# A change to a kernel

A Trainium2 kernel in Tile. Each change is traced through the code before it is run; then its result is given, and at the end why.

## The inputs

From the reference program:

~~~python
D_MODEL = 1024
BATCH = 1
SEQ = 512
DEPTH = 1
GRID_W = 64
CTX_LEN = 256
M_HEADS = 8
M_QK_DIM = 64
M_V_DIM = 128
M_QK = M_HEADS * M_QK_DIM
M_V = M_HEADS * M_V_DIM
M_CHUNK = 64
H_HEADS = 8
H_K_DIM = 128
H_V_DIM = 128
H_K = H_HEADS * H_K_DIM
H_V = H_HEADS * H_V_DIM
H_CHUNK = 16
FFN_HIDDEN = 2816
N_MOD = 9
EPS = 1e-6
PROJ_SIZES = (M_QK, M_QK, M_V, M_V, 2 * M_HEADS, 2 * M_HEADS,
              H_K, 2 * H_K, H_V, H_V, D_MODEL, D_MODEL)
ATTN_HEADS = 8
KV_HEADS = 2
HEAD_DIM = 64
Q_PER_KV = ATTN_HEADS // KV_HEADS
ATTN_WIDTH = ATTN_HEADS * HEAD_DIM
KV_WIDTH = KV_HEADS * HEAD_DIM
SSM_WIDTH = D_MODEL - ATTN_WIDTH
SSM_GROUP = 16
SSM_GROUPS = SSM_WIDTH // SSM_GROUP
SSM_STATE = 64
CMP_BLOCK = 32
CMP_STRIDE = 16
CMP_HIDDEN = 256
SEL_BLOCK = 64
SEL_TOPN = 16
WINDOW = 512
Q_BLOCK = 128
FORCE_SCORE = 1.0e4
ROPE_THETA = 10000.0
FFN_DIM = 2816
CONV_WIDTH = 3
NORM_EPS = 1e-6
IN_WIDTH = ATTN_WIDTH + 6 * KV_WIDTH + 3 * ATTN_HEADS + SSM_WIDTH
def setup_inputs(seed=0):
    out = dict(first_inputs(seed))
    for name, value in second_inputs(seed + 1).items():
        if name != "x":
            out[name + "_2"] = value
    return out
def setup_inputs(seed=0):
    import zlib
    import numpy as np
    out = dict(_drawn_inputs(seed))
    spreads = {}
    factors = {'lam_re_2': 200.0,
     'lam_im_2': 32.24,
     'log_step_2': 38.008,
     'b_re_2': 36.68,
     'b_im_2': 38.072,
     'c_re_2': 37.624,
     'c_im_2': 37.152}
    for name, (base, spread) in spreads.items():
        noise = np.random.default_rng([zlib.crc32(name.encode()), seed]).standard_normal(out[name].shape)
        drawn = base * np.exp(spread * noise) if base else spread * noise
        out[name] = jnp.asarray(drawn.astype(out[name].dtype))
    for name, factor in factors.items():
        out[name] = (out[name] * factor).astype(out[name].dtype)
    return out
~~~

## The kernel

This version passes the check below. Parts that the changes do not touch are left out, as marked.

~~~python
from contextlib import ExitStack, contextmanager
import numpy as np
import concourse.bass as bass
import concourse.tile as tile
from concourse import mybir
from concourse.masks import make_identity
F32 = mybir.dt.float32
F32R = mybir.dt.float32r
BF16 = mybir.dt.bfloat16
I32 = mybir.dt.int32
U8 = mybir.dt.uint8
AF = mybir.ActivationFunctionType
# ... lines 13 to 22 left out
def _vec_items(i):
    yield "cv", np.concatenate([_cols(i["c"]), _cols(i["c_ctx"]), _cols(i["c_2"])], 1)
    yield "ada_b", _cols(i["ada_b"])
    yield "ada_b2", _cols(i["b_ada_2"])
    b = i["mix_b_in"][0]
    yield "b_mix", _cols(np.concatenate([b[0:1024], b[2048:3072], b[3104:6176], b[7200:10272]]))
    z = np.zeros(24, np.float32)
    yield "b_if", _cols(np.concatenate([b[3072:3080], z, b[3080:3088], z, b[3088:3096], z, b[3096:3104], z]))
    yield "lbl", np.concatenate([_cols(i["hgrn_lb_logits"][d, j]) for j in (0, 1) for d in (0, 1)], 1)
    yield "g_mn", _cols(i["mlstm_norm"])
    yield "g_hn", _cols(i["hgrn_norm"])
    cw = i["conv_w_2"][0]
    yield "cw", np.concatenate([_cols(cw[t]) for t in range(3)], 1)
    yield "cb", _cols(i["conv_b_2"])
    yield "g_attn", _cols(i["attn_norm_g_2"])
    yield "g_ssm", _cols(i["ssm_norm_g_2"])
    yield "b_glu", _cols(i["b_glu_2"])
    yield "pe_k", _cols(i["pe_k_2"])
    yield "pe_v", _cols(i["pe_v_2"])
    yield "lam_re", _cols(i["lam_re_2"])
    yield "lam_im", _cols(i["lam_im_2"])
    yield "lstep", np.repeat(i["log_step_2"].reshape(16, 2), 64, axis=1).T
    yield "g_ffn1", _cols(i["ffn1_norm"])
    yield "g_mix", _cols(i["mix_norm"])
    yield "g_ffn2", _cols(i["ffn2_norm"])
    yield "g_final", _cols(i["final_norm"])
    yield "g_n1", _cols(i["norm1_g_2"])
    yield "g_n2", _cols(i["norm2_g_2"])
    yield "g_nf", _cols(i["normf_g_2"])
def _layout(i):
# ... lines 53 to 57 left out
    out["vec"] = np.concatenate([a for _, a in items], 1)
# ... lines 59 to 76 left out
    out["ada_r"] = rows(i["ada_w"][0][:, 2 * D :])
    out["ada_r2"] = rows(i["w_ada_2"][0])
# ... lines 79 to 125 left out
class Net:
    bg = None
    kinds = {}
    def __init__(self, tc, ins, offs):
        self.tc, self.nc, self.ins, self.offs = tc, tc.nc, ins, offs
        self.uid = 0
        self.bgs = ExitStack()
    def nm(self, p):
        self.uid += 1
        return f"{p}_{self.uid}"
# ... lines 136 to 138 left out
    def pool(self, **k):
        if k.get("space") != bass.MemoryType.DRAM:
            k["reuse_waits"] = "tile"
        return self.tc.tile_pool(**k)
    def setup(self, es):
        nc, tc = self.nc, self.tc
        self.cp = cp = es.enter_context(self.pool(name="const", bufs=1))
        self.wp = es.enter_context(self.pool(name="wts", bufs=3))
        self.xp = es.enter_context(self.pool(name="xres", bufs=1))
        self.hp = es.enter_context(self.pool(name="hp", bufs=8))
        self.pp = es.enter_context(self.pool(name="psum", bufs=1, space=PSUM))
        self.dp = es.enter_context(self.pool(name="spill", bufs=1, space=bass.MemoryType.DRAM))
        self.vec = cp.tile(list(self.ins["vec"].shape), F32, name="vec")
        nc.sync.dma_start(self.vec, self.ins["vec"])
# ... lines 153 to 162 left out
        self.mod2 = cp.tile([128, 6, KT], F32, name="mod2")
# ... lines 164 to 170 left out
    def split_w(self, raw, shape, pool=None):
# ... lines 172 to 176 left out
        nc.vector.tensor_tensor(lo, raw, hi.bitcast(F32), ALU.subtract)
# ... lines 178 to 220 left out
    def ada_product(self, w, outs, bias, chunk, b, tag):
# ... lines 222 to 225 left out
        row = self.adp.tile([2, 256], F32, tag="arow", name=self.nm("arow"), bufs=1)
# ... lines 227 to 233 left out
    def c_rows(self, ids):
        nc = self.nc
        t = self.adp.tile([128, len(ids), D], F32, tag="crow", name=self.nm("crow"), bufs=1)
        for i, ci in enumerate(ids):
            nc.sync.dma_start(t[:, i], self.ins["c_rows"][ci].partition_broadcast(128))
        nc.scalar.activation(t, t, AF.Silu)
        return t
    def ada_steps(self, src, bias, ids, jobs, done=None):
        nc = self.nc
        cr = self.c_rows(ids)
        todo = [(c, b0 + b, b, outs) for c, b0, outs in jobs for b in range(4)]
        def load(i):
            if i < len(todo):
                w = self.adp.tile([128, 2, D], F32, tag="araw", name=self.nm("araw"), bufs=2)
                nc.sync.dma_start(w, src[todo[i][1]])
                return w
        w = load(0)
        for i, (c, _, b, outs) in enumerate(todo):
            nxt = load(i + 1)
            for n, o in enumerate(outs):
                for h in range(2):
                    k = 2 * b + h
# ... lines 256 to 262 stand in the diff
                if done:
                    done(c)
            w = nxt
    @contextmanager
    def rank(self, n):
# ... lines 268 to 276 stand in the diff
        self.bg = None
        self.bgs.close()
    def ssq(self, width, pool=None, tag="tok"):
        acc, rs = [(pool or self.hp).tile([128, T], F32, tag=tag, name=self.nm(n)) for n in ("ssum", "rs")]
        return dict(acc=acc, rs=rs, width=width)
    def ssq_add(self, st, src, sl, k, eng=None, scale=1.0):
        nc = self.nc
        acc = st["acc"][:, sl]
        with self.rank(-100):
# ... lines 286 to 316 left out
    def new_xm(self, es):
        self.xmt = self.xm_tiles(T, "xm", es.enter_context(self.pool(name="xmx", bufs=1, side="right")))
# ... lines 319 to 323 left out
    def norm_tile(self, xm, x, rs, a, sh, k, sl, pool=False):
# ... lines 325 to 328 left out
        if pool:
# ... lines 330 to 332 left out
            nc.vector.tensor_tensor(lo, t, hi.bitcast(F32), ALU.subtract)
        else:
            nc.vector.scalar_tensor_tensor(t, x, ak, rs[:, sl], ALU.mult, ALU.mult)
            nc.scalar.activation(hi, t, AF.Identity, bias=sk)
            nc.vector.scalar_tensor_tensor(lo, t, sk, hi.bitcast(F32), ALU.add, ALU.subtract)
# ... lines 338 to 344 left out
    HALVES = (slice(0, TC), slice(TC, T))
    def ffn(self, segs, w_in, w_out, act=None, group0=None, tail=None, nlast=2):
        nc = self.nc
        NG = 11
        def act_in(j, ps, hs):
            for si, (xm, wd, _, _) in enumerate(segs):
                if act is not None:
                    sa = act(ps[si][0], ps[si][1], j)
                else:
                    sa = self.tp.tile([128, T], F32, tag="sq", name=self.nm("sa"), bufs=4)[:, :wd]
                    nc.scalar.activation(sa, ps[si][0], AF.Silu)
                    nc.vector.tensor_tensor(sa, sa, ps[si][1], ALU.mult)
# ... lines 357 to 371 stand in the diff
                ps = self.in_psum(segs)
                if j == 0:
                    for si, (xm, wd, _, _) in enumerate(segs):
                        for sl in self.HALVES[: wd // TC]:
                            for k in range(KT):
                                xh, xl = [a[:, sl] for a in xm[k]]
                                for ai in range(2):
                                    p, (wh, wl) = ps[si][ai][:, sl], ws[ai][k]
                                    nc.tensor.matmul(p, wh, xh, start=k == 0, stop=False)
                                    nc.tensor.matmul(p, wl, xh, start=False, stop=False)
                            for k in range(KT):
                                for ai in range(2):
                                    nc.tensor.matmul(ps[si][ai][:, sl], ws[ai][k][0], xm[k][1][:, sl], start=False,
                                                     stop=k == KT - 1)
                else:
                    for ai in range(2):
# ... lines 388 to 395 stand in the diff
            w = lambda n: [(wh[:, n * 128 : n * 128 + 128], wl[:, n * 128 : n * 128 + 128]) for wh, wl in ww]
            for n2 in range(0, KT, 2):
                for si, (_, wd, res, gt) in enumerate(segs):
                    po = None
                    for n in (n2, n2 + 1):
                        if wd == T or n == n2:
                            po = self.bank("o", [128, 2, 256] if wd < T else [128, 512])
# ... lines 403 to 415 stand in the diff
                for si in reversed(range(len(segs))):
                    _, wd, res, gt = segs[si]
                    for sl in self.HALVES[: wd // TC]:
                        xs = [(a[:, sl], b[:, sl]) for a, b in hs[si]]
                        for n in range(KT):
                            p = self.bank("au"[n % 2])[:, :TC]
                            c = slice(n * 128, n * 128 + 128)
                            self.mm3(p, [(a[:, c], b[:, c]) for a, b in ww], xs)
                            r = res[n][:, sl]
                            nc.vector.scalar_tensor_tensor(r, p, gt[:, n : n + 1], r, ALU.mult, ALU.add)
                            tail(si, n, sl)
        hs = []
        for gi in range(NG):
            if gi == NG - 1:
# ... lines 430 to 437 stand in the diff
    def in_psum(self, segs):
        ps = []
        for seg in segs:
            if seg[1] == T:
                ps.append([self.bank(tg) for tg in "au"])
            else:
                pc = self.bank("c", [128, 2, 256])
                ps.append([pc[:, 0], pc[:, 1], pc.rearrange("p a t -> p (a t)")])
        return ps
    def block1_ffn1(self):
        nc, tc = self.nc, self.tc
        with ExitStack() as es:
            pool = lambda **k: es.enter_context(self.pool(**k))
            self.kinds = dict(u="a", c="p", o="t")
            self.tp = pool(name="tmp", bufs=2, side="right")
            segs = [(self.xm, T, None, None), (self.cm, TC, None, None)]
            with self.pool(name="start", bufs=4) as sp, self.pool(name="adas", bufs=2, side="right") as self.adp:
                group0 = self.ffn1_start(self.xmt, self.cmt, segs, sp)
            self.adp = self.bgs.enter_context(self.pool(name="ada", bufs=2, side="right"))
            self.gate_bounds()
            self.hhp = pool(name="hid", bufs=6)
            hx = self.cp.tile([128, 2, KT], F32, name="hgate1")
            mx, mc = self.modx, self.modc
            def done(c):
                if c == 2:
# ... lines 463 to 469 stand in the diff
                    st[si] = self.ssq(D)
                self.ssq_add(st[si], (self.xk, self.hr)[si][n][:, sl], sl, n, nc.vector if sl.start else nc.gpsimd)
                if n == KT - 1:
                    ps = self.bank("o")
                    self.ssq_rstd(st[si], sl, ps)
            self.ffn([(segs[0][0], T, self.xk, hx[:, 0]), (segs[1][0], TC, self.hr, hx[:, 1])],
                     self.ins["ffn1_in"], self.ins["ffn1_out"], group0=group0, tail=tail, nlast=3)
            g = self.v("g_mix")
            self.norm_mod(self.cmt, self.hr, st[1]["rs"], self.coef(g, mc[:, 4]), mc[:, 3], self.HALVES[:1])
            self.norm_mod(self.xmt, self.xk, st[0]["rs"], self.coef(g, mx[:, 4]), mx[:, 3], self.HALVES)
    def ffn1_start(self, xm, cm, segs, sp):
        nc = self.nc
        aw, g = self.ins["ada_w"], self.v("g_ffn1")
        self.xk = [self.xr[:, k] for k in range(KT)]
        araw, wraw = {}, {}
        def ld(b):
            for c in (1, 0):
                p = (self.adp, 2) if b == 0 else (sp, 5)
                araw[c, b] = p[0].tile([128, KT, 256], F32, tag="araw", name=self.nm("araw"), bufs=p[1])
                nc.sync.dma_start(araw[c, b], aw[c * 4 + b])
        def ldw(b):
            wraw[b] = self.load_w(self.ins["ffn1_in"][0:4][:, :, 2 * b : 2 * b + 2].rearrange("j p k m -> p j k m"), [4, 2, 128])
        for k in range(0, KT, 4):
            nc.sync.dma_start(self.xr[:, k : k + 4], self.ins["x"][k : k + 4].rearrange("k p t -> p k t"))
# ... lines 494 to 502 left out
        for k in range(0, KT, 2):
            nc.sync.dma_start(hr[k // 2], self.ins["ctx"][k : k + 2].rearrange("k p t -> p k t"))
# ... lines 505 to 511 left out
        full, half = slice(0, T), slice(0, TC)
# ... lines 513 to 517 left out
        ps = [self.in_psum(segs) for _ in range(2)]
# ... lines 519 to 536 left out
        def ctx(b):
            for c in [c for c in (1, 0) if (c, b) in cacc]:
                self.ada_finish([cacc[c, b]], [self.modc[:, c]], "ada_b", c, b, "o")
            s2 = slice(2 * b, 2 * b + 2)
# ... lines 541 to 544 left out
        for b in range(4):
            rest = [c for c in (1, 0) if (c, b) not in on_pe]
            for c in (1, 0):
                if c not in rest:
                    self.ada_product(araw[c, b], [self.modx[:, c], self.modc[:, c]], "ada_b", c, b, "o")
            accs = [self.ada_dot(araw[c, b], 0) for c in rest]
            for c, acc in zip(rest, accs):
                self.ada_finish([acc], [self.modx[:, c]], "ada_b", c, b, "o")
            ws[b] = self.split_w(wraw[b], [4, 2, 128])
            s2 = slice(2 * b, 2 * b + 2)
# ... lines 555 to 557 left out
            for c in rest:
                cacc[c, b] = self.ada_dot2(araw[c, b], 1, self.adp)
# ... lines 560 to 573 left out
    def mix_consts_in(self, tp):
# ... lines 575 to 591 left out
        nc.vector.tensor_tensor(self.m8, e16, e8, ALU.subtract)
# ... lines 593 to 595 left out
        nc.vector.tensor_tensor(self.mU, e8, self.mL, ALU.subtract)
# ... lines 597 to 602 left out
    def gate_bounds(self):
# ... lines 604 to 608 left out
        for j in range(2):
            nc.vector.tensor_tensor(e[:, j], l[:, j], m, ALU.subtract)
# ... lines 611 to 624 left out
    def mix_w(self, j):
        h, l = self.weights(self.ins["mix_fm"][j], [KT, 128])
        return [(h[:, k], l[:, k]) for k in range(KT)]
    def proj(self, w, seg, halves=False, tag="p"):
# ... lines 629 to 631 left out
        for sl in self.HALVES if halves else (slice(0, wd),):
            self.mm3(ps[:, sl], w, [[a[:, sl] for a in x] for x in xs], int(halves))
        return ps
    def vproj(self, src, bias, pool, tag, ones_col, nbs=range(4), bufs=6):
        nc = self.nc
        wd = 130 if ones_col else 128
        v = [pool.tile([128, 2 * len(nbs), wd], F32, tag=tag, name=self.nm("v"), bufs=bufs) for _ in range(6)]
# ... lines 639 to 655 left out
        for ni, nb in enumerate(nbs):
            bt = self.tp.tile([128, 256], F32, tag="vb", name=self.nm("vb"))
            nc.sync.dma_start(bt, self.ins["mix_vb"][bias, nb * 256 : nb * 256 + 256].partition_broadcast(128))
# ... lines 659 to 674 left out
    def hgrn_dir(self, h, d, q):
# ... lines 676 to 692 left out
        G = w.tile([128, 64, 9], F32, tag="w9", bufs=1, name=self.nm("G"))
# ... lines 694 to 717 left out
        lo, hi = slice(0, 4), slice(4, 8)
# ... lines 719 to 758 left out
    def hgrn_head(self, h, v):
# ... lines 760 to 771 left out
        X, Z, Y1, Y2 = [self.bank("a") for _ in range(4)]
        flat = [[D2[d][i].rearrange("p b e -> p (b e)") for i in range(2)] for d in range(2)]
        for Y, (qf, kf) in ((Y1, flat[0]), (Y2, flat[1])):
            for c in range(4):
                cs = slice(c * 128, c * 128 + 128)
                mm(Y[:, cs], kf[:, cs], qf[:, cs], start=True, stop=True)
        (Qf, Kf, pf, sf, _, _), (Qb, Kb, pb, sb, _, _) = D2
        for lv, dst, hb in ((3, X, 128), (2, X, 64), (1, X, 32), (0, Z, 128)):
# ... lines 780 to 791 left out
            for c in range(4):
                for b in range(128 // hb):
                    bs = slice(c * 128 + b * hb, c * 128 + b * hb + hb)
# ... lines 795 to 836 left out
        po = self.bank("o", [128, 4, 128])
        for c in range(4):
            cs = slice(c * 128, c * 128 + 128)
            mm(po[:, c], at[:, cs], v[c][:, h], start=True, stop=False)
            mm(po[:, c], QE[0][:, cs], S[0][:, c], start=False, stop=False)
            mm(po[:, c], QE[1][:, cs], S[1][:, 3 - c], start=False, stop=True)
        o = self.hp.tile([128, 4, 128], F32, tag="tok", name=self.nm("hh"))
        for c in range(4):
            nc.scalar.activation(o[:, c], po[:, c], AF.Square, accum_out=self.ssh[:, c, h : h + 1])
        nc.scalar.activation(o, po, AF.Copy)
        return o
    def block1_hgrn(self):
        tc, nc = self.tc, self.nc
        with self.pool(name="vh", bufs=1) as vp:
            with self.pool(name="xperm", bufs=16) as self.wk:
                v = self.vproj(self.ins["mix_hv"], 1, vp, "hv", False)
            with self.pool(name="wk", bufs=2) as self.wk:
                self.hh = [self.hgrn_head(h, v) for h in range(8)]
    def mlstm_rows(self, rp):
# ... lines 856 to 860 left out
        I_, Fg = row("gi"), row("gf")
# ... lines 862 to 871 left out
        nc.vector.scalar_tensor_tensor(Fg, Fg, 0.0, e, ALU.min, ALU.subtract)
# ... lines 873 to 879 left out
        nc.vector.tensor_tensor(a, I_, b, ALU.subtract)
# ... lines 881 to 888 left out
        for c in range(4):
            cs = slice(c * 128, c * 128 + 128)
            nc.vector.tensor_tensor_scan(M[:, cs], a[:, cs], a[:, cs], m_[:, c : c + 1], ALU.max, ALU.max)
            l = slice(c * 128 + 127, c * 128 + 128)
# ... lines 893 to 897 left out
        nc.vector.tensor_tensor(dec, m_[:, 0:4], ML, ALU.subtract)
        nc.scalar.activation(dec, dec, AF.Exp)
        wi, ws = [self.hp.tile([128, T], F32, tag="tok", name=self.nm("wis"))[:NR] for _ in range(2)]
        fl = Fg[:, :T]
        for c in range(4):
            cs = slice(c * 128, c * 128 + 128)
# ... lines 904 to 930 left out
        for d in range(2):
# ... lines 932 to 934 left out
            nc.vector.tensor_tensor(self.MS[64 + 32 * d : 72 + 32 * d], src, hi.bitcast(F32), ALU.subtract)
# ... lines 936 to 974 left out
    def mlstm_half(self, hf):
# ... lines 976 to 992 left out
        v = self.vproj(self.ins["mix_mv"], 0, w, "mv", True, (2 * hf, 2 * hf + 1))
# ... lines 994 to 1001 left out
        for d in range(2):
            order = (0, 1, 2) if d == 0 else (3, 2, 1)
            hs = slice(hf * 4, hf * 4 + 4)
# ... lines 1005 to 1011 left out
            for p in range(2):
                p0 = self.bank("t", [128, 130])
                p1 = self.bank("o", [128, 3, 130])
                for hh in range(2):
                    h4 = p * 2 + hh
                    rs = slice(hh * 64, hh * 64 + 64)
# ... lines 1018 to 1027 left out
        for h4 in range(4):
            h = hf * 4 + h4
            p, bs = h4 // 2, slice(h4 % 2 * 64, h4 % 2 * 64 + 64)
            P = self.bank("P")
            for c in range(4):
                cs = slice(c * 128, c * 128 + 128)
                mm(P[:, cs], k[p][bs, cs], q[p][bs, cs], start=True, stop=True)
            H = w.tile([128, 4, 2, 130], F32, tag="H", name=self.nm("H"))
            for d in range(2):
# ... lines 1037 to 1040 left out
                for c in range(4):
                    cs = slice(c * 128, c * 128 + 128)
                    nc.scalar.activation(A[:, cs], B[:, cs], AF.Exp, bias=self.TS[:, d, c, 0, h : h + 1], scale=-1.0)
                nc.vector.tensor_tensor(A, A, P, ALU.mult)
                for c in range(4):
                    cs = slice(c * 128, c * 128 + 128)
                    po = self.bank("tp"[c % 2], [128, 2, 130])
                    mm(po[:, 1], q[p][bs, cs], C[p, d][bs, c if d == 0 else 3 - c], start=True, stop=True)
                    mm(po[:, 0], A[:, cs], v[c][:, h4], start=True, stop=True)
                    nc.scalar.activation(H[:, c, d], po[:, 1], AF.Copy, scale=self.TS[:, d, c, 1, h : h + 1])
                    nc.vector.tensor_tensor(H[:, c, d], H[:, c, d], po[:, 0], ALU.add)
# ... lines 1052 to 1063 left out
    def block1_mlstm(self):
        tc, nc = self.tc, self.nc
        with self.pool(name="wkm", bufs=2, side="right") as self.wk:
# ... lines 1067 to 1071 left out
    def split(self, pool, tag, src, bufs):
        hl = [pool.tile([128, T], F32R, tag=tag, name=self.nm("sp"), bufs=bufs) for _ in range(2)]
        self.split_into(hl, src)
        return hl
    def split_into(self, hl, src):
        self.nc.scalar.activation(hl[0], src, AF.Copy)
        self.nc.vector.tensor_tensor(hl[1], src, hl[0].bitcast(F32), ALU.subtract)
    def mix_heads(self, w):
        nc = self.nc
        bm = self.v("b_mix")
        hm, hh = [], []
        for kind, tok, j, gain, out, ss in ((1, self.hh, self.HG, "g_hn", hh, self.ssh), (0, self.hm, self.MO, "g_mn", hm, self.ssm)):
# ... lines 1084 to 1106 left out
        return hm, hh
    def block1_merge(self, xd):
        nc, tc = self.nc, self.tc
        bm = self.v("b_mix")
        with self.pool(name="wkf", bufs=2) as w, self.pool(name="ht", bufs=32) as self.ht:
            hm, hh = self.mix_heads(w)
            mg = []
            for n in range(KT):
                parts = []
                for j, pw, hv in ((self.GM, "proj_m", hm), (self.GH, "proj_h", hh)):
# ... lines 1117 to 1119 left out
                    h_, l_ = self.weights(self.ins[pw][n], [KT, 128])
# ... lines 1121 to 1131 left out
    def out_proj(self, name, xs, gate, a, sh, ks=range(KT)):
# ... lines 1133 to 1135 left out
        for sl in self.HALVES:
            for i, n in enumerate((6, 7, 0, 1, 2, 3, 4, 5) if sl.start else range(KT)):
                h, l = held.pop(n) if n in held else self.weights(self.ins[name][n], [KT, 128])
# ... lines 1139 to 1147 left out
    def block1_mix(self):
        nc, tc = self.nc, self.tc
        with self.pool(name="mc", bufs=1) as self.mc, self.pool(name="tmpm", bufs=2) as self.tp:
# ... lines 1151 to 1154 left out
            with self.pool(name="mp", bufs=1, side="right") as self.mp:
                self.kinds = dict(o="t")
                with self.pool(name="rows", bufs=1, side="right") as rp:
                    self.mlstm_rows(rp)
                self.mix_consts()
                self.block1_hgrn()
                self.kinds = dict(P="p", o="a")
                self.block1_mlstm()
            self.cms.close()
            self.kinds = {}
            self.block1_merge(xd)
    def block1_ffn2(self):
        nc, tc = self.nc, self.tc
        with ExitStack() as es:
# ... lines 1169 to 1183 stand in the diff
                    st[:] = self.ssq(D), self.ssq(D)
                x = self.xk[n][:, sl]
                self.ssq_add(st[0], x, sl, n, nc.gpsimd)
                self.ssq_add(st[1], x, sl, n, nc.vector, scale=self.v("g_final")[:, n : n + 1])
                if n == KT - 1:
                    with self.rank(-100):
                        self.final_rstd(st, sl)
            self.ffn([(self.xm, T, self.xk, hx)], self.ins["ffn2_in"], self.ins["ffn2_out"], tail=tail, nlast=3)
            gf = self.v("g_final")
            a = self.coef(self.v("g_n1"), self.mod2[:, 1])
            nc.vector.tensor_tensor(a, a, gf, ALU.mult)
            self.norm_mod(self.xmt, self.xk, st[1]["rs"], a, self.mod2[:, 0], self.HALVES, range(KT))
            self.rx = st[0]["rs"]
    def final_rstd(self, st, sl):
        nc = self.nc
        ps = [self.bank("o") for _ in range(2)]
# ... lines 1200 to 1211 left out
    def run(self, out):
        with ExitStack() as es:
            self.setup(es)
            with ExitStack() as self.xs, ExitStack() as self.xs2:
                self.new_xm(self.xs)
                with ExitStack() as self.cms:
                    cp = self.cms.enter_context(self.pool(name="cmx", bufs=1, side="right"))
# ... lines 1219 to 1227 left out
    def s5_tables(self, w, tag):
        nc = self.nc
        G, N = 16, 128
        TT, mult, add, sub = nc.vector.tensor_tensor, ALU.mult, ALU.add, ALU.subtract
# ... lines 1232 to 1235 left out
                return w.tile(list(shape), F32, name=f"s5s{cnt[0]}", tag=tag, bufs=2)
            if hp:
                return self.hp.tile(list(shape), F32, tag="tok", name=f"s5s{cnt[0]}")
            return w.tile(list(shape), F32, name=f"s5s{cnt[0]}", tag=f"s5s{cnt[0]}", bufs=1)
        lr, li = self.v("lam_re"), self.v("lam_im")
        step, mag, th, n = sm(), sm(), sm(), sm()
        nc.scalar.activation(step, self.v("lstep"), AF.Exp)
        TT(mag, lr, step, mult)
        r8 = sm()
# ... lines 1245 to 1255 stand in the diff
        hp = sm((N, 1))
        nc.vector.memset(hp, float(np.pi / 2))
        nc.scalar.activation(ab, th, AF.Abs)
        nc.scalar.activation(u_im, th, AF.Sin)
        nc.scalar.activation(u_re, ab, AF.Sin, bias=hp[:, 0:1], scale=-1.0)
        P = [sm((N, G, 9)), sm((N, G, 9))]
        nc.vector.memset(P[0][:, :, 0], 1.0)
        nc.vector.memset(P[1][:, :, 0], 0.0)
        TT(P[0][:, :, 1], mag, u_re, mult)
        TT(P[1][:, :, 1], mag, u_im, mult)
        t1, t2 = sm(), sm()
        def cmul(o, a, b):
            TT(t1, a[0], b[0], mult)
            TT(t2, a[1], b[1], mult)
            TT(o[0], t1, t2, sub)
            TT(t1, a[0], b[1], mult)
            TT(t2, a[1], b[0], mult)
            TT(o[1], t1, t2, add)
# ... lines 1274 to 1279 stand in the diff
        TT(t2, li, li, mult)
        TT(den, t1, t2, add)
        nc.vector.reciprocal(den, den)
        TT(t1, nre, lr, mult)
# ... lines 1284 to 1289 stand in the diff
        TT(fim, fim, den, mult)
        bcw = sm((N, 2, G, 16))
        nc.sync.dma_start(bcw, self.ins["s5"][0:2].rearrange("x p g c -> p x g c"))
        cpad = sm((N, 2, G, 32))
        nc.gpsimd.memset(cpad, 0.0)
        for i in range(2):
            nc.sync.dma_start(cpad[:, i, :, 0:16], self.ins["s5"][2 + i])
        nc.vector.tensor_scalar(cpad[:, 1, :, 0:16], cpad[:, 1, :, 0:16], -1.0, None, mult)
        c3 = lambda a: a.unsqueeze(2).broadcast_to([N, G, 16])
        BB = [sm((N, G, 16), True), sm((N, G, 16), True)]
        tb = sm((N, G, 16), True)
        for o, (x, y), op in ((BB[0], (0, 1), sub), (BB[1], (1, 0), add)):
# ... lines 1302 to 1312 stand in the diff
        pw = U[-1]
        tr = sm((N, G, 32), True)
        m = 1
        while m < 64:
            b_ = [a.unsqueeze(2).broadcast_to([N, G, m]) for a in pw]
            lo = [r[:, :, 0:m] for r in rot]
            hi = [r[:, :, m : 2 * m] for r in rot]
            t = tr[:, :, 0:m]
# ... lines 1321 to 1326 stand in the diff
            m *= 2
            if m < 64:
# ... lines 1329 to 1334 stand in the diff
        for i in range(2):
            nc.gpsimd.dma_start(self.s5d["rot"][i], rot[i])
        nc.gpsimd.dma_start(self.s5d["r8"], r8)
        b4 = [a.unsqueeze(2).broadcast_to([N, G, 8, 16]) for a in BB]
        c4 = [cpad[:, x, :, 0:16].unsqueeze(2).broadcast_to([N, G, 8, 16]) for x in range(2)]
# ... lines 1340 to 1362 stand in the diff
                tt = w.tile([N, 4, N], F32, tag="s5e", name=self.nm("s5e"), bufs=2)
                nc.scalar.activation(tt, pt, AF.Copy)
                nc.gpsimd.dma_start(self.s5d["bin"][part, :, q4 * 4 : q4 * 4 + 4], tt)
            for b2 in range(2):
                pt = self.bank(tag, [N, 4, N])
                for x in range(4):
                    for gq in range(4):
                        g = (b2 * 4 + x) * 4 + gq
                        rows = slice(g % 2 * 64, g % 2 * 64 + 64)
                        nc.tensor.matmul(pt[32 * gq : 32 * gq + 32, x], cpad[rows, part, g // 2],
                                         W1[rows, g // 2].rearrange("p t c -> p (t c)"), start=True, stop=True)
                dst = krow if part == 0 else ksum
# ... lines 1375 to 1379 left out
            for x in range(4):
                nc.tensor.transpose(pt[:, x], ksum[:, b2 * 4 + x], self.ident)
            nc.scalar.activation(kr[:, b2 * 16 : b2 * 16 + 16].rearrange("p (x g) c -> p x g c", x=4),
                                 pt.rearrange("p x (g c) -> p x g c", g=4)[:, :, :, 0:16], AF.Copy)
        zt = sm((N, 512), True)
        nc.gpsimd.memset(zt, 0.0)
        for t in range(8):
            r = 16 * (t + 1)
            nc.gpsimd.dma_start(self.s5d["m"][0:r, t], kr[N - r :].rearrange("p g c -> p (g c)"))
# ... lines 1389 to 1395 stand in the diff
        TT, mult, add, sub = nc.vector.tensor_tensor, ALU.mult, ALU.add, ALU.subtract
        mm, gp = nc.tensor.matmul, nc.gpsimd
        N, G = 128, 4
        d = self.s5d
        r8 = wl.tile([N, 16], F32, name="r8", bufs=1)
        nc.sync.dma_start(r8, d["r8"])
        def load(q):
            gs, cs = slice(q * G, q * G + G), slice(q * 128, q * 128 + 128)
            t = lambda shape, tag, n: (self.wp if tag[0] == "w" else wl).tile([N] + shape, F32, tag=tag, name=self.nm(n))
# ... lines 1405 to 1408 left out
            nc.sync.dma_start(bi, d["bin"][:, :, gs].rearrange("x p g n -> p x g n"))
            nc.sync.dma_start(rot, d["rot"][:, :, gs].rearrange("x p g n -> p x g n"))
            nc.sync.dma_start(M, d["m"][:, :, cs].rearrange("p t (g c) -> p t g c", g=8))
            nc.sync.dma_start(co, d["out"][:, :, gs].rearrange("x p g n -> p x g n"))
            dsk = wl.tile([64, 128], F32, tag="dsk", name=self.nm("dsk"))
            nc.sync.dma_start(dsk, self.ins["d_skip"][0, cs].partition_broadcast(64))
            return bi, co, M, rot, dsk, zq
        for q in range(4):
# ... lines 1417 to 1425 left out
            gp.tensor_tensor(z3, z3, dsk.rearrange("j (g c) -> j g c", g=8).unsqueeze(2).broadcast_to([64, 8, 8, 16]), mult)
            dec = wl.tile([N, G, 64], F32, tag="dec", name=self.nm("dec"))
            gp.tensor_copy(dec, r8[:, q * G : q * G + G].unsqueeze(2).broadcast_to([N, G, 64]))
            gp.memset(dec[:, :, 0], 0.0)
            pin = self.bank("s", [N, 2, G, 64])
            for part in range(2):
                for x in range(G):
                    for par in range(2):
                        rows = slice(64 * par, 64 * par + 64)
                        mm(pin[rows, part, x], bi[:, part, x, rows], u[:, 2 * x + par], start=True, stop=True)
# ... lines 1436 to 1439 left out
            TT(x_, pin, bc(c), mult)
            TT(t1, pin, bc(s_), mult)
            TT(x_[:, 0], x_[:, 0], t1[:, 1], add)
            TT(x_[:, 1], x_[:, 1], t1[:, 0], sub)
# ... lines 1444 to 1447 left out
            gp.memset(S[:, :, :, 0], 0.0)
            t1 = wl.tile([N, 2, G, 64], F32, tag="xt", name=self.nm("xt"))
            TT(S[:, :, :, 1:], x_, bc(c), mult)
            gp.tensor_tensor(t1, x_, bc(s_), mult)
            TT(S[:, 0, :, 1:], S[:, 0, :, 1:], t1[:, 1], sub)
            TT(S[:, 1, :, 1:], S[:, 1, :, 1:], t1[:, 0], add)
            yield
            rows = [slice(par * 64, par * 64 + 64) for par in range(2)]
# ... lines 1456 to 1463 left out
            for par in range(2):
                TT(zq[:, par::2], z3[:, par::2], py[rows[par]], add)
# ... lines 1466 to 1469 left out
            yield
    def in2_w(self, j):
        h, l = self.weights(self.ins["in2_fm"][j], [KT, 128])
# ... lines 1473 to 1488 left out
    def vtok2(self, nb, pool=None):
        ww = []
        for kh in range(2):
            h, l = self.weights(self.ins["in2_v"][nb, kh], [4, 256], pool)
            ww += [(h[:, k], l[:, k]) for k in range(4)]
        yield
        for c2 in range(2):
# ... lines 1496 to 1499 left out
            yield ps
# ... lines 1501 to 1507 left out
    def compress(self, xk, xv, w):
# ... lines 1509 to 1516 left out
        for i4 in range(8):
            wt = []
            for n in ("w_ck1", "w_cv1"):
                t = w.tile([128, 2, 256], F32, tag="wc1", name=self.nm("wc1"), bufs=4)
                nc.sync.dma_start(t, self.ins[n][i4 * 2 : i4 * 2 + 2].rearrange("i p n -> p i n"))
# ... lines 1522 to 1535 left out
        for b, n in enumerate(("w_ck2", "w_cv2")):
            nc.sync.dma_start(w2[:, b], self.ins[n].rearrange("i p n -> p i n"))
        return ht, w2
    def attn_operands(self, wl, w):
        nc = self.nc
        mm = nc.tensor.matmul
        N = 128
# ... lines 1543 to 1545 left out
        for br in range(2):
            r = self.rope(self.proj2(self.in2_w(6 + br)), w)
            kk = []
            for g in range(2):
                kh = wl.tile([N, T], F32R, name=f"kh{br}{g}")
                kl = wl.tile([N, T], F32R, name=f"kl{br}{g}")
                own, oth = slice(64 * g, 64 * g + 64), slice(64 - 64 * g, 128 - 64 * g)
                nc.scalar.activation(kh[own], r[own], AF.Copy)
                nc.scalar.activation(kh[oth], r[own], AF.Copy)
                nc.vector.tensor_tensor(kl[own], r[own], kh[own].bitcast(F32), ALU.subtract)
# ... lines 1556 to 1563 left out
        for g in range(2):
# ... lines 1565 to 1569 left out
            for half in range(2):
                rs = slice(64 * half, 64 * half + 64)
                nc.vector.tensor_copy(kh[rs, 0:31], src)
                nc.vector.tensor_tensor(kl[rs, 0:31], src, kh[rs, 0:31].bitcast(F32), ALU.subtract)
            kcs.append((kh, kl))
        VB = []
# ... lines 1576 to 1585 left out
        for p in range(4):
            r = self.rope(self.proj2(self.in2_w(2 + p)), w)
            for e in range(2):
                t = wl.tile([N, T], F32R, name=f"qs{2 * p + e}")
                own, oth = slice(64 * e, 64 * e + 64), slice(64 - 64 * e, 128 - 64 * e)
                nc.scalar.activation(t[own], r[own], AF.Copy)
                nc.vector.tensor_tensor(t[oth], r[own], t[own].bitcast(F32), ALU.subtract)
                qs.append(t)
        wg = w.tile([N, KT, 24], F32, tag="wg", name="wg", bufs=1)
        nc.sync.dma_start(wg, self.ins["in2_g"])
# ... lines 1596 to 1598 left out
        nc.vector.tensor_tensor(gl, wg, gh.bitcast(F32), ALU.subtract)
# ... lines 1600 to 1606 left out
        gt = wl.tile([N, 4, 8, 3], F32, name="gt")
        nc.scalar.activation(gt.rearrange("p c h b -> p c (h b)"), pt, AF.Copy)
# ... lines 1609 to 1612 left out
        bufs = w.tile([N, 2, 2, T], F32, tag="flat", name="pcw", bufs=1)
# ... lines 1614 to 1626 left out
        for g, (sc, s) in enumerate(pcw):
# ... lines 1628 to 1634 left out
            nc.vector.tensor_tensor(s, s, m.unsqueeze(3).broadcast_to([N, 4, 4, 32]), ALU.subtract)
# ... lines 1636 to 1639 left out
            nc.vector.tensor_tensor(m, m, gt[:, :, 4 * g : 4 * g + 4, 0], ALU.mult)
            nc.vector.tensor_tensor(s, s, m.unsqueeze(3).broadcast_to([N, 4, 4, 32]), ALU.mult)
        PC = []
        for g, (_, s) in enumerate(pcw):
# ... lines 1644 to 1649 left out
        V = wl.tile([N, 4, 256], F32, name="V")
        v0 = self.vtok2(0)
        next(v0)
# ... lines 1653 to 1660 left out
        return qs, ks, V, VB, PC, gt, idr, mask
    def attn_heads(self, ops, w, oT, between):
        nc = self.nc
        mm = nc.tensor.matmul
        N = 128
        qs, ks, V, VB, PC, gt, idr, mask = ops
        ev = 0
        for p in range(4):
            between(p)
            po = self.bank("o", [N, T])
            g = p // 2
            heads = [(2 * p + e, slice(64 * e, 64 * e + 64)) for e in range(2)]
            for br in range(2):
                kh, kl = ks[br][g]
                PT = []
                for h, _ in heads:
                    pT = w.tile([N, 10, N], F32, tag="PT", name=self.nm("PT"), bufs=4)
                    for cs in ((0, 1), (2,), (3,)):
# ... lines 1679 to 1697 left out
                        for i, c in enumerate(cs):
                            nk = 128 * (c + 1)
                            nc.gpsimd.tensor_scalar(P[:, i, :nk], P[:, i, :nk], st[:, 3, i : i + 1], gt[:, c, h, 1 + br : 2 + br],
# ... lines 1701 to 1712 left out
                if br == 0:
                    for h, rows in heads:
                        mm(po[rows], VB[g][:, h % 4], PC[g], start=True, stop=False)
                vo = br * 128 + g * 64
                for c in range(4):
                    for j in range(c + 1):
                        for (h, rows), pT in zip(heads, PT):
                            mm(po[rows, c * 128 : c * 128 + 128], V[:, j, vo : vo + 64], pT[:, c * (c + 1) // 2 + j],
                               start=False, stop=br == 1 and c == 3 and j == 3)
            nc.scalar.activation(oT[p], po, AF.Copy)
    def mix2_norm(self, xs, gain, pool, tag, bufs):
        nc = self.nc
        st = self.ssq(512, self.tp)
        out = [[pool.tile([128, T], F32R, tag=tag, name=self.nm("cat"), bufs=bufs) for _ in range(2)] for _ in range(4)]
# ... lines 1727 to 1735 left out
    def block2_mix(self):
        nc, tc = self.nc, self.tc
        with self.pool(name="awl", bufs=1) as wl:
            z2 = self.dp.tile([64, 8, 512], F32, name="z2")
            self.kinds = {}
            with self.pool(name="vw", bufs=2) as w:
                zt = [self.hp.tile([128, 512], F32, tag="tok", name=self.nm("zt")) for _ in range(4)]
                vs = [self.vtok2(1, w), self.vtok2(2)]
                for v in vs:
                    next(v)
                for c2 in range(2):
                    for nb, v in enumerate(vs):
                        ps = next(v)
# ... lines 1749 to 1755 left out
            with self.pool(name="aw", bufs=2) as w:
                self.rot = w.tile([128, 128], F32, name="rot", bufs=1)
                nc.sync.dma_start(self.rot, self.ins["rot"])
                self.cos = w.tile([128, T], F32, name="cos", bufs=1)
                nc.sync.dma_start(self.cos, self.ins["rope"][0])
                self.sin = w.tile([128, T], F32, name="sin", bufs=1)
                nc.sync.dma_start(self.sin, self.ins["rope"][1])
                ops = self.attn_operands(wl, w)
            self.xs.close()
            oT, yT = self.oT, _ = [[self.hp.tile([128, T], F32, tag="tok", name=self.nm("oT")) for i in range(4)] for _ in range(2)]
            with self.pool(name="awc", bufs=2) as w, ExitStack() as es:
                self.kinds = dict(s="p", o="p")
                s5 = self.s5_scan(z2, es.enter_context(self.pool(name="s5l", bufs=2, side="right")), yT)
                def between(p):
                    next(s5)
                    next(s5)
                    if p == 3:
                        for _ in s5:
# ... lines 1774 to 1776 left out
                        self.tp = self.glus.enter_context(self.pool(name="glu", bufs=2, side="right"))
# ... lines 1778 to 1780 left out
    def glu(self, yT):
# ... lines 1782 to 1785 left out
        for n in range(4):
            h, l = self.weights(self.ins["w_glu"][n], [4, 128])
# ... lines 1788 to 1793 left out
    def block2_merge(self):
        self.kinds = {}
        with self.pool(name="tmpc", bufs=2) as self.tp, self.pool(name="cat", bufs=8) as cat:
            xs = self.mix2_norm(self.oT, "g_attn", cat, "cat", 8) + self.sm
            self.out_proj("w_o", xs, self.mod2[:, 2], self.coef(self.v("g_n2"), self.mod2[:, 4]), self.mod2[:, 3],
# ... lines 1799 to 1807 left out
    def block2_ffn(self, out):
        nc, tc = self.nc, self.tc
        with ExitStack() as es:
            pool = lambda **k: es.enter_context(self.pool(**k))
# ... lines 1812 to 1831 left out
            self.ffn([(self.xm, T, self.xk, self.mod2[:, 5])], self.ins["up"], self.ins["down"],
# ... lines 1833 to 1840 left out
def kernel(**inputs):
    import concourse.bacc as bacc
    from concourse.bass_utils import run_bass_kernel_spmd
    arrays, offs = _layout(inputs)
    nc = bacc.Bacc("TRN2", target_bir_lowering=False, num_devices=1)
    feeds, ins = {}, {}
    for name, a in arrays.items():
        feeds[f"in_{name}_dram"] = a
        ins[name] = nc.dram_tensor(f"in_{name}_dram", a.shape, mybir.dt.from_np(a.dtype), kind="ExternalInput").ap()
    out = nc.dram_tensor("out_0_dram", (KT, 128, T), F32, kind="ExternalOutput").ap()
    with tile.TileContext(nc, schedule_with_timeline_sim=True) as tc:
        Net(tc, ins, offs).run(out)
    r = run_bass_kernel_spmd(nc, [feeds], core_ids=[0])
    return r.results[0]["out_0_dram"].reshape(D, T).T[None]
~~~

## The check

Each version is built for the chip and then run in the instruction-level simulator with its race detector on. The run must end, and the outputs must be finite and agree with the reference within bounds. A version can fail by a data race, a semaphore race, a deadlock, NaN or inf, wrong values, a read of memory that it has not written, or a refusal by the build. The simulator fills memory that was never written with NaN and refuses most reads of bytes that still belong to an earlier tile. Tile gives a tile its slot at its first write; tiles of one tag take their slots in the order in which the code first writes them, while other ready work may be reordered; a deadlock over slots is found when the kernel is built.

## Change 1, to the kernel above

~~~diff
--- before.py
+++ after.py
@@ -256,7 +256,7 @@
                     junk = self.adp.tile([128, D], BF16, tag="ajunk", name=self.nm("ajunk"), bufs=1)
                     nc.vector.scalar_tensor_tensor(junk, w[:, h], 1.0, cr[:, n], ALU.mult, ALU.mult,
                                                    accum_out=o[:, k : k + 1])
-                yield
+                    yield
             if b == 3:
                 for o in outs:
                     nc.vector.tensor_tensor(o, o, self.v(bias, c * KT, KT), ALU.add)
@@ -268,9 +268,11 @@
         self.tc.cur_priority += n
         yield
         self.tc.cur_priority -= n
-    def tick(self):
+    def tick(self, n=1):
         if self.bg is not None:
-            next(self.bg, None)
+            with self.tc.issue_after(self.anchor.ins):
+                for _ in range(n):
+                    next(self.bg, None)
     def drain(self):
         for _ in self.bg or ():
             pass
@@ -357,15 +359,14 @@
                 hh = self.hhp.tile([128, wd], F32R, tag=f"hh{si}", name=self.nm("hh"), bufs=6)
                 hl = self.hhp.tile([128, wd], F32R, tag=f"hl{si}", name=self.nm("hl"), bufs=6)
                 nc.scalar.activation(hh, sa, AF.Copy)
-                nc.vector.tensor_tensor(hl, sa, hh.bitcast(F32), ALU.subtract)
+                self.anchor = nc.vector.tensor_tensor(hl, sa, hh.bitcast(F32), ALU.subtract)
                 hs[si].append((hh, hl))
         def stage_in(gi):
             hs = [[] for _ in segs]
             for jj, j in enumerate((gi * 2, gi * 2 + 1)):
                 if gi == 0 and group0 is not None:
                     act_in(j, group0[jj], hs)
-                    self.tick()
-                    self.tick()
+                    self.tick(self.pace[0])
                     continue
                 ww = [self.weights(w_in[2 * j + ai], [KT, 128]) for ai in range(2)]
                 ws = [[(wh[:, k], wl[:, k]) for k in range(KT)] for wh, wl in ww]
@@ -388,8 +389,7 @@
                         for si, (xm, wd, _, _) in enumerate(segs):
                             self.mm3(ps[si][ai], ws[ai], xm)
                 act_in(j, ps, hs)
-                self.tick()
-                self.tick()
+                self.tick(self.pace[0])
             return hs
         def stage_out(gi, hs):
             ww = [self.weights(w_out[gi * 2 + jj], [D]) for jj in range(2)]
@@ -403,13 +403,14 @@
                         p = po if wd == T else po[:, n - n2]
                         self.mm3(p, w(n), hs[si])
                         if wd == T:
-                            nc.vector.scalar_tensor_tensor(res[n], p, gt[:, n : n + 1], res[n], ALU.mult, ALU.add)
+                            self.anchor = nc.vector.scalar_tensor_tensor(res[n], p, gt[:, n : n + 1], res[n],
+                                                                         ALU.mult, ALU.add)
                     if wd < T:
                         for n in (n2, n2 + 1):
-                            nc.vector.scalar_tensor_tensor(res[n], po[:, n - n2], gt[:, n : n + 1], res[n],
-                                                           ALU.mult, ALU.add)
+                            self.anchor = nc.vector.scalar_tensor_tensor(res[n], po[:, n - n2], gt[:, n : n + 1], res[n],
+                                                                         ALU.mult, ALU.add)
                 if n2 % 4 == 2:
-                    self.tick()
+                    self.tick(self.pace[1])
         def finish(gi, hs):
             with self.pool(name="wlast", bufs=4, side="right") as wl:
                 ww = [self.weights(w_out[gi * 2 + jj], [D], wl if jj < 4 else None) for jj in range(2 * nlast)]
@@ -430,8 +431,7 @@
                 self.drain()
             hs.append(stage_in(gi))
             if gi == 1:
-                self.tick()
-                self.tick()
+                self.tick(2)
             if 0 < gi <= NG - nlast:
                 stage_out(gi - 1, hs[gi - 1])
         finish(NG - nlast, [sum(h, []) for h in zip(*hs[-nlast:])])
@@ -463,7 +463,11 @@
                     nc.vector.tensor_scalar(hx[:, 0], mx[:, 2], 0.5, None, ALU.mult)
                     nc.vector.tensor_scalar(hx[:, 1], mc[:, 2], 0.5, None, ALU.mult)
             jobs = [(c, 4 * c - 8, (mx[:, c], mc[:, c]) if c < 5 else (mx[:, c],)) for c in range(2, 9)]
-            self.bg = self.ada_steps(self.ins["ada_r"], "ada_b", (0, 1), jobs, done)
+            jobs2 = [(c, 4 * c, (self.mod2[:, c],)) for c in range(6)]
+            def bg():
+                yield from self.ada_steps(self.ins["ada_r"], "ada_b", (0, 1), jobs, done)
+                yield from self.ada_steps(self.ins["ada_r2"], "ada_b2", (2,), jobs2)
+            self.bg, self.pace = bg(), (4, 3)
             st = [None, None]
             def tail(si, n, sl):
                 if st[si] is None:
@@ -1169,15 +1173,10 @@
             pool = lambda **k: es.enter_context(self.pool(**k))
             self.kinds = dict(u="a", s="p", o="t")
             self.tp, self.hhp = pool(name="tmp", bufs=2, side="right"), pool(name="hid", bufs=6)
-            self.adp = self.bgs.enter_context(self.pool(name="ada", bufs=2, side="right"))
             s5p = self.bgs.enter_context(self.pool(name="s5t", bufs=1, side="right"))
             hx = self.cp.tile([128, KT], F32, name="hgate2")
             nc.vector.tensor_scalar(hx, self.modx[:, 8], 0.5, None, ALU.mult)
-            jobs = [(c, 4 * c, (self.mod2[:, c],)) for c in range(6)]
-            def bg():
-                yield from self.ada_steps(self.ins["ada_r2"], "ada_b2", (2,), jobs)
-                yield from self.s5_tables(s5p, "s")
-            self.bg = bg()
+            self.bg, self.pace = self.s5_tables(s5p, "s"), (2, 1)
             st = [None, None]
             def tail(si, n, sl):
                 if st[0] is None:
@@ -1245,11 +1244,13 @@
         nc.scalar.activation(r8, mag, AF.Exp, scale=8.0)
         nc.scalar.activation(mag, mag, AF.Exp)
         TT(th, li, step, mult)
+        yield
         big = 1.5 * 2.0 ** 23
         nc.vector.tensor_scalar(n, th, 1.0 / (2 * np.pi), big, mult, add)
         nc.vector.tensor_scalar(n, n, big, None, sub)
         for c in (6.28125, 0.00193500518798828125, 3.0199159819567e-7):
             nc.vector.scalar_tensor_tensor(th, n, -c, th, mult, add)
+        yield
         lim = 3.1415925
         nc.vector.tensor_scalar(th, th, lim, -lim, ALU.min, ALU.max)
         u_re, u_im, ab = sm(), sm(), sm()
@@ -1274,6 +1275,7 @@
         at = lambda k: (P[0][:, :, k], P[1][:, :, k])
         for k in range(2, 9):
             cmul(at(k), at(k // 2), at(k - k // 2))
+            yield
         nre, den, fre, fim = sm(), sm(), sm(), sm()
         nc.vector.tensor_scalar(nre, P[0][:, :, 1], 1.0, None, sub)
         TT(t1, lr, lr, mult)
@@ -1284,6 +1286,7 @@
         TT(t2, P[1][:, :, 1], li, mult)
         TT(fre, t1, t2, add)
         TT(fre, fre, den, mult)
+        yield
         TT(t1, P[1][:, :, 1], lr, mult)
         TT(t2, nre, li, mult)
         TT(fim, t1, t2, sub)
@@ -1302,11 +1305,13 @@
             TT(o, bcw[:, x], c3(fre), mult)
             TT(tb, bcw[:, y], c3(fim), mult)
             TT(o, o, tb, op)
+            yield
         U = [(u_re, u_im)]
         for _ in range(3):
             o = (sm(), sm())
             cmul(o, U[-1], U[-1])
             U.append(o)
+            yield
         rot = [sm((N, G, 64), tag="s5r") for _ in range(2)]
         nc.vector.memset(rot[0][:, :, 0], 1.0)
         nc.vector.memset(rot[1][:, :, 0], 0.0)
@@ -1321,6 +1326,7 @@
             TT(hi[0], lo[0], b_[0], mult)
             TT(t, lo[1], b_[1], mult)
             TT(hi[0], hi[0], t, sub)
+            yield
             TT(hi[1], lo[0], b_[1], mult)
             TT(t, lo[1], b_[0], mult)
             TT(hi[1], hi[1], t, add)
@@ -1329,6 +1335,7 @@
                 o = (sm(), sm())
                 cmul(o, pw, pw)
                 pw = o
+            yield
         dt = lambda shape, nm: self.dp.tile(shape, F32, name=nm)
         self.s5d = dict(rot=dt([2, N, G, 64], "s5rot"), r8=dt([N, G], "s5r8"), bin=dt([2, N, G, N], "s5bin"),
                         out=dt([2, N, G, N], "s5out"), m=dt([N, 8, 512], "s5m"))
@@ -1340,23 +1347,19 @@
         pin = [p[:, :, 7::-1].unsqueeze(3).broadcast_to([N, G, 8, 16]) for p in P]
         pout = [p[:, :, 1:9].unsqueeze(3).broadcast_to([N, G, 8, 16]) for p in P]
         gp = nc.gpsimd.tensor_tensor
-        yield
-        def big4(x, y, part, s0, s1):
-            o = w.tile([N, G, 8, 16], F32, tag="s5b", name=self.nm("s5b"), bufs=2)
-            t = w.tile([N, G, 8, 16], F32, tag="s5b", name=self.nm("s5b"), bufs=2)
-            if part == 0:
-                gp(o, x[0], y[0], mult)
-                gp(t, x[1], y[1], mult)
-                gp(o, o, t, s0)
-            else:
-                gp(o, x[0], y[1], mult)
-                gp(t, x[1], y[0], mult)
-                gp(o, o, t, s1)
-            return o
+        def quarter(o, x, y, part, s0, s1, q4):
+            gs = slice(4 * q4, 4 * q4 + 4)
+            t = w.tile([N, 4, 8, 16], F32, tag="s5q", name=self.nm("s5q"), bufs=2)
+            gp(o[:, gs], x[0][:, gs], y[part][:, gs], mult)
+            TT(t, x[1][:, gs], y[1 - part][:, gs], mult)
+            gp(o[:, gs], o[:, gs], t, (s0, s1)[part])
+        big = lambda: w.tile([N, G, 8, 16], F32, tag="s5b", name=self.nm("s5b"), bufs=2)
         krow, ksum = [sm((N, 8, N), tag="s5r") for _ in range(2)]
         for part in range(2):
-            W1 = big4(pin, b4, part, sub, add)
+            W1 = big()
             for q4 in range(4):
+                quarter(W1, pin, b4, part, sub, add, q4)
+                yield
                 pt = self.bank(tag, [N, 4, N])
                 for x in range(4):
                     nc.tensor.transpose(pt[:, x], W1[:, q4 * 4 + x].rearrange("p t c -> p (t c)"), self.ident)
@@ -1389,7 +1392,10 @@
             if r < N:
                 nc.gpsimd.dma_start(self.s5d["m"][r:, t], zt[r:])
         for part in range(2):
-            o = big4(pout, c4, part, add, sub)
+            o = big()
+            for q4 in range(4):
+                quarter(o, pout, c4, part, add, sub, q4)
+                yield
             nc.gpsimd.dma_start(self.s5d["out"][part], o.rearrange("p g t c -> p g (t c)"))
     def s5_scan(self, z2, wl, yT):
         nc = self.nc
~~~

### Trace

1. The diff in order.
   - `ada_steps`: the `yield` moves inside `for h`, giving one product per step.
   - `tick(n)`: runs n steps inside `issue_after(self.anchor.ins)`.
   - `act_in` and `stage_out`: record `self.anchor`, a Vector instruction. Tick counts become `pace[0]`, `pace[1]` and 2.
   - `block1_ffn1`: `bg` now chains a second `ada_steps` over `ada_r2` into `mod2`. Tags touched are `crow`, `araw`, `ajunk`. Pace is (4, 3).
   - `block1_ffn2`: the `ada` pool and its jobs go; `bg` is `s5_tables` alone, pace (2, 1).
   - `s5_tables`: many new `yield`s. `big4` is replaced by `quarter` (tag `s5q`, 2 bufs, [128,4,8,16]) and `big` (tag `s5b`). Half of the products move from GpSimd to Vector.

2. Is the gate `hx` written before the first `stage_out` reads it? It is written in `done(2)`, reached when chunk 2 has finished.
   - Chunk 2 has 4 blocks, 2 outputs (`mx`, `mc`) and 2 halves: 16 products and 16 yields. Step 17 resumes after the last yield, adds the bias and calls `done(2)`.
   - Steps given: at gi=0, two `act_in` calls with `tick(4)` give 8. At gi=1 the count reaches 16, then `tick(2)` gives 18.
   - `stage_out(0, ...)` is traced only after that. 18 is at least 17, with one step to spare, so the write of `hx` is traced first and the dependency exists.

3. Does the whole chain finish inside its pool's life?
   - First part: c=2,3,4 give 3·4·2·2 = 48, and c=5..8 give 4·4·1·2 = 32, so 80. Second part: 6·4·2 = 48. The total is 128 yields.
   - Ticks before gi=10: `stage_in` 10·8 = 80, the extra 2, and `stage_out` for gi=1..8, 8·2·3 = 48. That is 130.
   - Whatever remained would be run by `self.drain()`, which stands before the last `stage_in` and is followed by `self.bgs.close()`. The `ada` pool outlives all its instructions.

4. Who reads the other modulation values? `modx` chunks 3 and 4 are read by `norm_mod` after `ffn` returns, hence after the drain. `mod2` is allocated in `setup`, and its first printed reads are `self.mod2[:, 1]` and `[:, 0]` after the second feed-forward. Moving its computation earlier only lengthens the gap. `ada_r2` and `ada_b2` are inputs in `_layout` and `_vec_items`.

5. Can the second `c_rows` damage the first? Tag `crow` has 1 buf: first [128,2,1024] (8 KiB), then [128,1,1024] (4 KiB) in the same slot. The second tile's first write is traced after the last product reading the first tile, so it waits for that release. The last reader depends only on instructions traced earlier, `araw` loads and anchors among them. With `cr[:, n]`, n is 0 only, which the one-row tile covers. For `araw`, 2 bufs: load i+1 is traced before the products of i and reuses the slot of i-1, whose products are already traced. The chain boundary starts a new `load(0)` after the last tile's reads. No cycle forms.

6. Can `issue_after` make a cycle? It adds edges from bg Vector instructions to the anchor. The anchor is always an instruction already traced: `act_in` sets it before `tick`, even for `group0`, and `stage_out` sets it before its tick. The anchor's inputs and slots (`hh`, `hl`, PSUM banks) depend only on instructions traced before it. Every edge points back in trace order. In `block2_ffn`, `bg` is None after `drain`, so the anchor is not consulted; `self.pace` still holds (2, 1), so that read succeeds.

7. The anchor is the return value of a Vector call and `.ins` is taken from it. The printed lines show no other use of `.ins`, so this is a residual doubt about the builder, not a traced fault.

8. `quarter` against `big4`.
   - Part 0: `x[0]*y[0]`, `x[1]*y[1]`, op s0. Part 1: `x[0]*y[1]`, `x[1]*y[0]`, op s1. `y[part]`, `y[1 - part]` and `(s0, s1)[part]` give exactly these.
   - q4=0 covers g 0..3, q4=1 covers 4..7, q4=3 covers 12..15. Transposes at q4 read `W1[:, q4 * 4 + x]`, x 0..3, the quarter just written. The `b2` matmuls read all 16 groups after the loop. `o` is complete before its DMA.
   - The 4-D operands keep dim 0 as partitions, and all inputs are fp32 in SBUF starting at partition 0. The Trainium skill's Vector page ties its hang to SBUF inputs starting in different quadrants; here both start in quadrant 0.
   - GpSimd writes `o[:, gs]`, Vector writes `t`, GpSimd reads both: a cross-engine dependency through tile accesses, which the framework tracks.

9. Slots of the tables. `s5b` 2 bufs now holds W1, W1, o, o in turn; the third waits for the first W1's last matmul, traced earlier. `s5q` uses 2·2 KiB = 4 KiB; t of quarter i+2 waits for the GpSimd combine of quarter i, traced earlier. Meanwhile the removed `ada` pool gave back 16 KiB (`araw`) plus `crow` and `ajunk`, so right-side space shrinks net. `s5r` still serves rot, rot, krow, ksum, the latter after the rot DMAs.

10. Do the new yields expose shared temporaries? `t1`, `t2`, `tb`, `tr` are private to the generator; no foreground line names them. The name `big` changes from a float to a lambda, but the float's two uses precede it. No yield falls between `self.bank(tag, ...)` and its evacuation in the `q4` loop: the new one is before the bank is taken. The bank tag `s` maps to `p`, while the foreground uses `a` and `t`. The `tok` tiles taken by `BB`, `tb`, `tr`, `zt` keep their order, and the tail's `ssq` tiles come after the drain.

11. Are the tables complete before use? `s5d` is read in `s5_scan`, long after `drain` exhausts the generator. Too few ticks would cost only time.

12. Forecast: no fault found. The riskiest access is the `stage_out(0)` read of `hx`, closed by `tick(2)` at gi=1 bringing 18 steps against 17 needed. What remains is the handling of `issue_after` and `.ins` in the builder. The version is expected to pass.

Verdict before the run: it passes the check (chance of passing: 87 in 100).

### Result

The version passed the check. It also gave the right result on a Trainium2 chip.

## Why change 1 passed

A near version read memory that it had not written, or went out of bounds:

~~~text
RuntimeError: Attempt to read data for sbuf tensor hgate1_734 (id: 113) accessed memory that's uninitialized
~~~

From that version to this one:

~~~diff
--- before.py
+++ after.py
@@ -367,5 +367,5 @@
                 if gi == 0 and group0 is not None:
                     act_in(j, group0[jj], hs)
-                    self.tick(4)
+                    self.tick(self.pace[0])
                     continue
                 ww = [self.weights(w_in[2 * j + ai], [KT, 128]) for ai in range(2)]
@@ -390,5 +390,5 @@
                             self.mm3(ps[si][ai], ws[ai], xm)
                 act_in(j, ps, hs)
-                self.tick(4)
+                self.tick(self.pace[0])
             return hs
         def stage_out(gi, hs):
@@ -411,5 +411,5 @@
                                                                          ALU.mult, ALU.add)
                 if n2 % 4 == 2:
-                    self.tick(3)
+                    self.tick(self.pace[1])
         def finish(gi, hs):
             with self.pool(name="wlast", bufs=4, side="right") as wl:
@@ -431,4 +431,6 @@
                 self.drain()
             hs.append(stage_in(gi))
+            if gi == 1:
+                self.tick(2)
             if 0 < gi <= NG - nlast:
                 stage_out(gi - 1, hs[gi - 1])
@@ -466,5 +468,5 @@
                 yield from self.ada_steps(self.ins["ada_r"], "ada_b", (0, 1), jobs, done)
                 yield from self.ada_steps(self.ins["ada_r2"], "ada_b2", (2,), jobs2)
-            self.bg = bg()
+            self.bg, self.pace = bg(), (4, 3)
             st = [None, None]
             def tail(si, n, sl):
@@ -1175,5 +1177,5 @@
             hx = self.cp.tile([128, KT], F32, name="hgate2")
             nc.vector.tensor_scalar(hx, self.modx[:, 8], 0.5, None, ALU.mult)
-            self.bg = self.s5_tables(s5p, "s")
+            self.bg, self.pace = self.s5_tables(s5p, "s"), (2, 1)
             st = [None, None]
             def tail(si, n, sl):
~~~

`stage_out(0, ...)` reads `hx`, allocated as `hgate1` and written only in `done(2)`. Tile derives a read-after-write edge from trace order, so the generator must reach `done(2)` before `stage_out` is traced.

With the `yield` inside `for h`, chunk 2 has 4 blocks × 2 outputs × 2 halves = 16 yields. The bias add and `done(c)` run on the 17th `next`. Two `stage_in` calls with two `self.tick(self.pace[0])` each, pace 4, give 16. `if gi == 1: self.tick(2)` makes 18, one more than needed, before `stage_out(0, ...)`.

The near version lacks exactly that `tick(2)`; its counts in the first feed-forward are otherwise the same 4 and 3. It stops at 16, so the multiply-add reading `gt` is traced before the write of `hgate1`. The message says the read of `hgate1_734` found uninitialized memory. Which instruction read it is not printed; the `gt[:, n : n + 1]` read of `stage_out` is likely. The kernel before the change had 8 yields for chunk 2 and 8 + 2 ticks, so the two `self.tick()` calls under the same `if gi == 1:` protected it there.

The rule comes from the code's trace order, confirmed by the message. The near version on a chip is not run.

The trace in hindsight. The forecast was right. Step 2 decided it: 16 yields, 17th step for `done(2)`, 18 given, and it named the line that the near version lacks. Step 3's counts hold on recount: 80 + 48 = 128 yields, 80 + 2 + 48 = 130 ticks, with the drain behind them.



The result settles step 7's open doubt: the builder accepts `self.anchor.ins` in `issue_after`, and no cycle arose. Step 9's net space claim follows from the printed shapes of `araw`, `crow`, `ajunk` and `s5q`. Step 11 rested on the left-out order of calls in `run`; the pass is consistent with it.

To carry over. When background work is cut into finer generator steps, recount the `next` calls needed to reach each side effect, such as the `done` callback, against those issued before the foreground code that reads its result is traced; the step after the last yield counts too.
